# A change to a kernel

A Trainium2 kernel in raw Bass. Each change is traced through the code before it is run; then its result is given, and at the end why.

## The inputs

From the reference program:

~~~python
D_MODEL = 1024
BATCH = 1
SEQ = 512
DEPTH = 2
CTX_LEN = 256
GRID_W = 64
EPS = 1e-6
FOURIER_GROUPS = 4
FOURIER_GD = 64
FOURIER_W = FOURIER_GROUPS * FOURIER_GD
ATT_HEADS = 8
ATT_KV_HEADS = 2
ATT_GROUP = ATT_HEADS // ATT_KV_HEADS
HEAD_DIM = 64
ATT_W = ATT_HEADS * HEAD_DIM
ATT_KV_W = ATT_KV_HEADS * HEAD_DIM
HG_HEADS = 4
HG_DK = 64
HG_DV = 64
HG_W = HG_HEADS * HG_DK
MIX_W = FOURIER_W + ATT_W + HG_W
OFF_FOURIER = 0
OFF_Q = OFF_FOURIER + FOURIER_W
OFF_K = OFF_Q + ATT_W
OFF_V = OFF_K + ATT_KV_W
OFF_FF = OFF_V + ATT_KV_W
OFF_FB = OFF_FF + HG_W
OFF_I = OFF_FB + HG_W
OFF_HQ = OFF_I + HG_W
OFF_G = OFF_HQ + HG_W
PROJ_W = OFF_G + HG_W
D_FF = -(-8 * D_MODEL // (3 * 256)) * 256
ROPE_THETA = 10000.0
Q_BLOCK = 128
HG_CHUNK = 64
N_EVEN = (DEPTH + 1) // 2
N_ODD = DEPTH // 2
D_FF_2 = 2816
NORM_EPS = 1e-6
ATTN_HEADS = 8
ATTN_WIDTH = ATTN_HEADS * HEAD_DIM
ROT_DIM = HEAD_DIM // 4
ROPE_THETA_2 = 500000.0
MOBA_BLOCK = 256
MOBA_TOPK = 3
MOBA_Q_CHUNK = 32
def setup_inputs(seed=0):
    out = dict(first_inputs(seed))
    for name, value in second_inputs(seed + 1).items():
        if name != "x":
            out[name + "_2"] = value
    return out
def setup_inputs(seed=0):
    import zlib
    import numpy as np
    out = dict(_drawn_inputs(seed))
    spreads = {}
    factors = {'q_norm': 8.0,
     'k_norm': 8.0,
     'hg_norm': 4.688,
     'lru_gate_a_b_2': 39.458,
     'lru_gate_x_b_2': 8.0}
    for name, (base, spread) in spreads.items():
        noise = np.random.default_rng([zlib.crc32(name.encode()), seed]).standard_normal(out[name].shape)
        drawn = base * np.exp(spread * noise) if base else spread * noise
        out[name] = __import__('jax').numpy.asarray(drawn.astype(out[name].dtype))
    for name, factor in factors.items():
        out[name] = (out[name] * factor).astype(out[name].dtype)
    return out
~~~

## The kernel

This version passes the check below. Parts that the changes do not touch are left out, as marked.

~~~python
from contextlib import ExitStack
import numpy as np
import concourse.bass as bass
from concourse import mybir
F32 = mybir.dt.float32
F32R = mybir.dt.float32r
U8 = mybir.dt.uint8
ALU = mybir.AluOpType
ACT = mybir.ActivationFunctionType
AX_X = mybir.AxisListType.X
P = 128
D = 1024
NC = D // P
SEQ, CTX = 512, 256
TOK = SEQ + CTX
BANK = 512
DEPTH = 2
HD = 64
DFF = 2816
GROUPS = [8, 8, 6]
PANEL = NC * 2 * P
EPS = 1e-6
MOD = 6 * NC
SH_A, SC_A, G_A, SH_F, SC_F, G_F = (NC * j for j in range(6))
UF, UQ, UK, UV, UFF, UFB, UI, UHQ, UG, UN = 0, 2, 6, 7, 8, 10, 12, 14, 16, 18
LEVELS = 7
SCALE = HD ** -0.5
NEG = -1e30
# ... lines 29 to 38 left out
COL, NCOL = column_map()
class Ticket:
    def __init__(self, sem, c, k=0, i=None):
        self.sem, self.c, self.k, self.i = sem, c, k, i
    def value(self):
        return self.i * self.k + self.c if self.k else self.c
    def at(self, step):
        return Ticket(self.sem, self.c + self.k * step)
class Carry:
    def __init__(self, book):
        self.t, self.stamp = [], None
        book.carries.append(self)
        self.book = book
    def set(self, *t):
        self.t, self.stamp = list(t), self.book.loop
    def add(self, *t):
        if self.stamp is not self.book.loop:
            self.t = []
        self.t, self.stamp = self.t + list(t), self.book.loop
# ... lines 58 to 71 stand in the diff
        final = {c: list(c.t) for c in self.carries if c.stamp is loop}
        for c, t, stamp in before:
# ... lines 74 to 86 stand in the diff
            for e in self.engines:
                e.flush()
        self.loop = None
        for c in self.carries:
            if c.stamp is loop:
# ... lines 92 to 98 stand in the diff
        self.book, self.e, self.sem, self.n, self.known, self.near = book, engine, sem, 0, {}, {}
        self.pending = []
        book.engines.append(self)
    def do(self, op, *args, inc=True, sem=None, **kw):
        if not self.book.dry:
            self.flush(op.__name__ in ("activation", "copy_predicated"))
            ins = op(*args, **kw)
            if sem is not None:
                ins.then_inc(sem, 1)
            elif inc:
                ins.then_inc(self.sem, 1)
        if sem is not None or not inc:
            return None
        self.n += 1
# ... lines 113 to 119 stand in the diff
        for t in tickets:
            if t is None:
                continue
            seen = self.near.get(t.sem) if t.k else self.known.get(t.sem)
            if t.k and (seen is None or seen[0] is not self.book.loop or seen[1] < t.c) or \
                    not t.k and (seen is None or seen < t.c):
                self.pending.append(t)
                if t.k:
                    self.near[t.sem] = (self.book.loop, t.c)
                else:
                    self.known[t.sem] = t.c
    def flush(self, fence=False):
        for t in self.pending:
            self.e.wait_ge(t.sem, t.value())
        if fence and any(t.k for t in self.pending):
            self.e.nop(nofuse=True)
        self.pending = []
    def take(self, carry):
        loop = self.book.loop
        if loop is None or carry.stamp is loop:
            self.wait(*carry.t)
        elif self.book.dry:
            loop["guards"].append((self, carry))
        elif carry in loop["final"]:
            self.wait(*[Ticket(t.sem, t.c - loop["per"][t.sem], loop["per"][t.sem], loop["i"])
                        if t.sem in loop["per"] else t for t in loop["final"][carry]])
        else:
# ... lines 147 to 157 stand in the diff
            return scope.enter_context(nc.sbuf_tensor(name, shape, dt))
        def semaphore(name):
            return stack.enter_context(nc.semaphore(name))
        book = Book(nc)
        T = Engine(book, nc.tensor, semaphore("tensor_done"))
        A = Engine(book, nc.scalar, semaphore("scalar_done"))
        V = Engine(book, nc.vector, semaphore("vector_done"))
        G = Engine(book, nc.gpsimd, semaphore("gpsimd_done"))
        SP = nc.sync
# ... lines 167 to 173 stand in the diff
        WL = [sb(f"WL{s}", [P, NC, 2 * P], F32R) for s in range(2)]
        C = sb("C", [P, NCOL])
# ... lines 176 to 186 stand in the diff
        def load(eng, *pairs):
            sem = semaphore(f"load_{loads[0]}")
            loads[0] += 1
            eng.flush()
            for dst, src in pairs:
                eng.e.dma_start(dst, src).then_inc(sem, 16)
            return Ticket(sem, 16 * len(pairs))
        def col(name, j=0, n=1):
            return C[:, ds(COL[name] + j, n)]
        def everyone(*engines):
            return [Ticket(e.sem, e.n) for e in (engines or (T, A, V, G))]
        for s in range(2):
            SP.dma_start(raw[:, s, :], panels[s]).then_inc(raw_in[s], 16)
        with nc.sync.Fori(1, n_panels // 2) as i:
            for s in range(2):
                SP.wait_ge(low_done, i * 2 + (s - 1))
# ... lines 203 to 208 stand in the diff
        def split(offset=0):
            n = split_n[0] + offset
            loop = book.loop
            k, i = (1, loop["i"]) if loop else (0, None)
            s = n % 2
            A.wait(Ticket(raw_in[s], 16 * (n // 2 + 1), 16 * k, i))
            A.take(used[s])
            A.do(ac.activation, WH[s].rearrange("p k n -> p (k n)"), raw[:, s, :], ACT.Copy, sem=high_done)
# ... lines 217 to 223 stand in the diff
            k2, i = (2, loop["i"]) if loop else (0, None)
            if not last:
# ... lines 226 to 231 stand in the diff
                    T.take(bank[2 + j])
                for k in range(nk):
                    T.wait(*ready(k))
                    for q, (w, x) in enumerate(((WH, XH), (WH, XL), (WL, XH))):
# ... lines 236 to 238 left out
                        if ctx:
                            t = T.do(te.matmul, PS[:, 2 + j, 0:CTX], lhsT, x[:, k, SEQ:TOK], start=st, stop=sp,
                                     inc=sp)
                bank[j].set(t)
                if ctx:
                    bank[2 + j].set(t)
# ... lines 245 to 251 stand in the diff
                    panel(u, nk, rhs, ready, ctx, epilogue, first + u, False)
# ... lines 253 to 260 stand in the diff
                panel(0, nk, rhs, ready, ctx, epilogue, first + 2 * pairs + u, final and u == left - 1)
# ... lines 262 to 290 stand in the diff
            return t
        def normed(XH, XL, ctx, gain, shift, free):
# ... lines 293 to 316 left out
        def split_chunks(XH, XL, src, n, ctx, src_ready, free):
            tickets = []
# ... lines 319 to 325 stand in the diff
                t = A.do(ac.activation, XH[:, c, 0:N], src(c)[:, 0:N], ACT.Copy)
                V.wait(t)
# ... lines 328 to 371 stand in the diff
                XL = sb(f"XL_{tag}", [P, NC, N], F32R, scope)
# ... lines 373 to 385 stand in the diff
                            A.wait(t)
# ... lines 387 to 401 left out
                        V.wait(ta)
# ... lines 403 to 405 left out
                        hid.set(tv)
# ... lines 407 to 431 stand in the diff
                for a, b, q in spans(ctx):
                    t = V.do(ve.scalar_tensor_tensor, X[:, ds(c, 1), a:b], PS[:, ds(2 * q + j, 1), 0:b - a],
# ... lines 434 to 439 stand in the diff
            A.wait(*src_t)
            A.take(c_SQ[0])
# ... lines 442 to 486 left out
        def attend(scope, tag, dest, n_chunks, prep, tiles, K, Vt, v_half, groups, t_kv, t_mask,
# ... lines 488 to 490 left out
            PT = [sb(f"PT{s}_{tag}", [P, TOK], F32, scope) for s in range(2)]
            OT = [sb(f"OT{s}_{tag}", [P, P], F32, scope) for s in range(2)]
# ... lines 493 to 499 stand in the diff
            for grp in range(groups):
                kv_of = (lambda c: grp) if groups > 1 else (lambda c: c)
                def body(i, grp=grp):
# ... lines 503 to 537 left out
                    def turn(x, t_exp):
# ... lines 539 to 559 left out
                        V.take(c_PT[b])
# ... lines 561 to 566 stand in the diff
                        b, nkt = x % 2, nk // P
# ... lines 568 to 580 left out
                        t = V.do(ve.tensor_scalar, OT[ob][:, h * HD:(h + 1) * HD], PS[:, 6, v0:v0 + HD], rinv[b][:],
# ... lines 582 to 605 stand in the diff
            A.wait(*t_dst)
            for j in range(n):
# ... lines 608 to 611 left out
                t = A.do(ac.activation, dst(j), PS[:, b, 0:P], ACT.Copy)
# ... lines 613 to 619 stand in the diff
                Z = sb(f"Z_{l}", [P, 2, SEQ], F32, scope)
                FX = sb(f"FX_{l}", [P, 2, SEQ // P, SEQ], F32, scope)
                FC = sb(f"FC_{l}", [P, 2, CTX // P, CTX], F32, scope)
                G.wait(*t_in)
                t_tab = load(G, (WF[:], w_four[l]), (FX[:], dft_x), (FC[:], dft_c))
# ... lines 625 to 631 stand in the diff
                    T.take(bank[b])
# ... lines 633 to 637 left out
                    t_ab = A.do(ac.activation, AB[:, tt].rearrange("p a b n -> p (a b n)"), PS[:, b, :], ACT.Copy)
# ... lines 639 to 645 stand in the diff
                            t = T.do(te.matmul, PS[:, fc, 0:n], AB[:, a // P + x // 2, fc, x % 2, :],
# ... lines 647 to 659 left out
# ... lines 660 to 666 stand in the diff
                kr = sb(f"kr_{l}", [P, TOK], F32, scope)
# ... lines 668 to 672 left out
                T.wait(t_tab)
                V.wait(t_tab)
# ... lines 675 to 683 left out
                N = TOK if ctx else SEQ
# ... lines 685 to 697 left out
# ... lines 698 to 704 stand in the diff
# ... lines 705 to 764 left out
                N = TOK if ctx else SEQ
# ... lines 766 to 916 left out
                def next_state(d, w):
# ... lines 918 to 934 left out
# ... lines 935 to 948 stand in the diff
                    t = head_norm(O[:, fc, 0:N], O[:, fc, 0:N], N, col("hg_norm", l), c_O.t)
# ... lines 950 to 970 stand in the diff
            outs = semaphore("out_landed")
            A.wait(*wait)
            A.flush()
            ac.dma_start(out, X[:, :, 0:SEQ]).then_inc(outs, 16)
            ac.wait_ge(outs, 16)
        with ExitStack() as first:
            cv = sb("cv", [P, NC, 2], F32, first)
            t = load(A, (cv[:], cvec))
            A.wait(t)
            t_cv = A.do(ac.activation, cv[:], cv[:], ACT.Silu)
# ... lines 981 to 995 stand in the diff
                    U = sb(f"U_{l}", [P, UN, TOK], F32, mixing)
                    with ExitStack() as scope:
                        XH = sb(f"XHp_{l}", [P, NC, TOK], F32R, scope)
# ... lines 999 to 1007 stand in the diff
                                ta = A.do(ac.activation, U[:, ds(c, 1), 0:SEQ], PS[:, j:j + 1, 0:SEQ], ACT.Copy)
                                bank[j].set(ta)
                                if ctx:
                                    V.wait(t)
                                    tv = V.do(ve.tensor_copy, U[:, ds(c, 1), SEQ:TOK], PS[:, 2 + j:3 + j, 0:CTX])
# ... lines 1013 to 1019 stand in the diff
                            gemm((UN - UHQ) // 2, NC, (XH, XL), ready, False, project(False), first=UHQ // 2)
# ... lines 1021 to 1023 left out
                    with ExitStack() as scope:
                        N = TOK if full else SEQ
# ... lines 1026 to 1074 stand in the diff
            with ExitStack() as scope:
                Y = sb(f"Y_{tag}", [P, NC, SEQ], F32, scope)
                c_Y = Carry(book)
                c_Y.set(*everyone())
                def down(c, grp, j, t):
# ... lines 1080 to 1083 left out
                        t = V.do(ve.tensor_copy, y, PS[:, j:j + 1, :])
# ... lines 1085 to 1095 stand in the diff
                KR = sb("KR2", [P, SEQ], F32, scope)
# ... lines 1097 to 1101 left out
                V.wait(t_tab)
# ... lines 1103 to 1111 left out
                attend(scope, "m", lambda c, q0: U[:, ds(c, 1), q0:q0 + P], 4, prep, tiles,
                       lambda kv, h, k0, n: KZ[h][:, k0:k0 + n],
# ... lines 1114 to 1120 stand in the diff
                r_, i_, u_, a_ = ([sb(f"lru_{n}{s}", [P, SEQ], F32, scope) for s in range(2)] for n in "riua")
# ... lines 1122 to 1139 left out
                for c in range(4):
# ... lines 1141 to 1175 left out
                    V.wait(t, t2)
# ... lines 1177 to 1180 left out
                    t = V.do(ve.tensor_tensor, U[:, 4 + c, :], r_[s][:], U[:, 16 + c, :], ALU.mult)
# ... lines 1182 to 1188 stand in the diff
                V.wait(*t_in)
# ... lines 1190 to 1202 left out
                    c_y[s].set(t)
# ... lines 1204 to 1212 stand in the diff
                with ExitStack() as scope:
# ... lines 1214 to 1221 stand in the diff
                    t = attention2(U, everyone())
# ... lines 1223 to 1225 left out
                with ExitStack() as scope:
# ... lines 1227 to 1241 stand in the diff
    for h in range(heads):
        base = (source if source is not None else h) * HD
        for first, w in pairs:
# ... lines 1245 to 1293 left out
    causal = np.where(np.arange(P)[None, :] <= np.arange(P)[:, None], 0, NEG).astype(f)
    return dict(mats=mats, rope1=rope1, rope2=rope2, dft_x=dft(SEQ), dft_c=dft(CTX), masks=masks, causal=causal,
                head_mask=np.repeat(np.eye(2, dtype=f), HD, 0))
# ... lines 1297 to 1307 left out
    both = np.concatenate([gate.reshape(D, DFF // P, P), up.reshape(D, DFF // P, P)], 2).reshape(D, 2 * DFF)
    both = column_panels(both)
    out, at = [], 0
    for nk in GROUPS:
# ... lines 1312 to 1335 left out
    panels = np.concatenate(parts, 0)
    assert len(panels) % 2 == 0, len(panels)
    ada = np.concatenate([column_panels(a["w_ada"][l]) for l in range(DEPTH)], 0)
# ... lines 1339 to 1344 left out
    return dict(xT=xT, cvec=cvec, cols=np.ascontiguousarray(cols), panels=panels, ada_panels=ada, w_four=w_four,
                lru_gates=gates, **tables())
# ... lines 1347 to 1358 left out
~~~

## The check

Each version is built for the chip and then run in the instruction-level simulator with its race detector on. The run must end, and the outputs must be finite and agree with the reference within bounds. A version can fail by a data race, a semaphore race, a deadlock, NaN or inf, wrong values, a read of memory that it has not written, or a refusal by the build. The simulator fills memory that was never written with NaN and refuses most reads of bytes that still belong to an earlier tile. The race detector takes semaphore waits and drains, with what follows from them, as order. Queue order serves between TensorE's matmuls and transposes, except in the row-tile case below; on another engine it does not order a compute instruction's write after an earlier compute instruction's read, whatever the distance. It also counts as data races, when nothing orders them, two engines on one PSUM bank and 32-partition quadrant, reads included; two matmuls from different row tiles of one tiling mode into one bank and quadrant; and two Pool instructions in which different Q7 cores both read or both write the same 16 partitions, the cores being counted from each operand's start partition. A wait on an engine's compute instruction covers its earlier compute instructions. Most reads of SBUF or PSUM bytes last written under another tensor's name are refused, padding included.

## Change 1, to the kernel above

~~~diff
--- before.py
+++ after.py
@@ -58,14 +58,18 @@
 class Book:
     def __init__(self, nc):
         self.nc, self.engines, self.carries, self.loop, self.dry = nc, [], [], None, False
-    def repeat(self, steps, body):
+    def repeat(self, steps, body, peel=False):
         if steps == 1:
             body(0)
             return
+        first = 0
+        if peel:
+            body(0)
+            first = 1
         before = [(c, list(c.t), c.stamp) for c in self.carries]
         base = {e: e.n for e in self.engines}
         known = {e: dict(e.known) for e in self.engines}
-        self.loop, self.dry = {"guards": [], "final": {}, "per": {}, "i": None}, True
+        self.loop, self.dry = {"guards": [], "final": {}, "per": {}, "i": None, "first": first}, True
         loop = self.loop
         body(0)
         per = {e.sem: e.n - base[e] for e in self.engines}
@@ -74,13 +78,15 @@
             c.t, c.stamp = t, stamp
         for e in self.engines:
             e.n, e.known = base[e], known[e]
+        for c, t in final.items():
+            final[c] = [Ticket(x.sem, x.c - per[x.sem] * first) if x.sem in per else x for x in t]
         self.loop, self.dry = None, False
         for engine, carry in loop["guards"]:
             if carry in final:
                 engine.wait(*carry.t)
         for e in self.engines:
             e.flush()
-        with self.nc.Fori(0, steps) as i:
+        with self.nc.Fori(first, steps) as i:
             loop.update(per=per, final=final, i=i)
             self.loop = loop
             body(i)
@@ -92,7 +98,7 @@
                 c.t, c.stamp = [t.at(steps - 1) for t in c.t], None
         for e in self.engines:
             assert e.n == base[e] + per[e.sem]
-            e.n = base[e] + steps * per[e.sem]
+            e.n = base[e] + (steps - first) * per[e.sem]
             e.near = {}
 class Engine:
     def __init__(self, book, engine, sem):
@@ -113,7 +119,8 @@
         loop = self.book.loop
         if loop is None:
             return Ticket(self.sem, self.n)
-        return Ticket(self.sem, self.n, loop["per"].get(self.sem, 0), loop["i"])
+        per = loop["per"].get(self.sem, 0)
+        return Ticket(self.sem, self.n - per * loop["first"], per, loop["i"])
     def wait(self, *tickets):
         if self.book.dry:
             return
@@ -147,11 +154,9 @@
             self.wait(*carry.t)
 def ds(start, n):
     return slice(start, start + n) if isinstance(start, int) else bass.ds(start, n)
-MARKS = []
 def program(nc, xT, cvec, cols, panels, ada_panels, w_four, lru_gates, mats, rope1, rope2, dft_x, dft_c, masks,
-            causal, head_mask, out, dbg=None, stop=None):
-    n_panels = panels.shape[0] if stop is None else \
-        dict(mix0=14, ffn0=48, mix1=62, ffn1=96, b00=130, b01=144, b02=178, b10=212, b11=228)[stop]
+            causal, head_mask, out):
+    n_panels = panels.shape[0]
     stack = ExitStack()
     with stack:
         def sb(name, shape, dt=F32, scope=stack):
@@ -167,7 +172,7 @@
         te, ac, ve, gp = nc.tensor, nc.scalar, nc.vector, nc.gpsimd
         raw_in = [semaphore(f"panel_landed_{s}") for s in range(2)]
         high_done, low_done = semaphore("panel_high"), semaphore("panel_low")
-        ada_in = [semaphore(f"ada_landed_{s}") for s in range(2)]
+        ada_in = [semaphore(f"ada_landed_{s}") for s in range(8)]
         X = sb("X", [P, NC, TOK])
         raw = sb("raw", [P, 2, PANEL])
         WH = [sb(f"WH{s}", [P, NC, 2 * P], F32R) for s in range(2)]
@@ -176,11 +181,14 @@
         M = sb("M", [P, mats.shape[1], P])
         mod = sb("mod", [P, DEPTH, MOD, 2])
         SQ = [sb(f"SQ{s}", [P, TOK]) for s in range(2)]
+        SS = sb("SS", [P, TOK])
         RS = sb("RS", [P, TOK])
+        eps = sb("eps", [P, 1])
+        one = sb("one", [P, 1])
         HM = sb("HM", [P, 2])
         PS = stack.enter_context(nc.psum_tensor("PS", [P, 8, BANK], F32))
         bank = [Carry(book) for _ in range(8)]
-        c_SQ, c_RS, c_X, c_XN = [Carry(book), Carry(book)], Carry(book), Carry(book), Carry(book)
+        c_SQ, c_RS, c_SS, c_X = [Carry(book), Carry(book)], Carry(book), Carry(book), Carry(book)
         ONES, EYE, BO, RQ, D0, D1, R0, R1, R2, DC, DS = (M[:, j, :] for j in range(11))
         stack.enter_context(nc.Block())
         loads = [0]
@@ -203,6 +211,8 @@
                 SP.dma_start(raw[:, s, :], panels[bass.ds(i * 2 + s, 1)].rearrange("a p n -> p (a n)"))\
                     .then_inc(raw_in[s], 16)
         t_const = load(G, (C[:], cols), (M[:], mats), (HM[:], head_mask))
+        t_eps = V.do(ve.memset, eps[:], EPS)
+        t_one = V.do(ve.memset, one[:], 1.0)
         t_cv_x = load(A, (X[:, :, :], xT))
         split_n = [0]
         used = [Carry(book), Carry(book)]
@@ -217,7 +227,7 @@
             V.wait(Ticket(high_done, n + 1, 2 * k, i))
             V.do(ve.tensor_tensor, WL[s].rearrange("p k n -> p (k n)"), raw[:, s, :],
                  WH[s].bitcast(F32).rearrange("p k n -> p (k n)"), ALU.subtract, sem=low_done)
-        def panel(n_local, nk, rhs, ready, ctx, epilogue, p, last):
+        def panel(n_local, nk, rhs, ready, ctx, epilogue, p, last, beside=None):
             n = split_n[0] + n_local
             s = n % 2
             loop = book.loop
@@ -226,6 +236,8 @@
                 split(n_local + 1)
             XH, XL = rhs
             for j in range(2):
+                if beside:
+                    beside(j)
                 T.wait(Ticket(low_done, n + 1, k2, i))
                 T.take(bank[j])
                 if ctx:
@@ -245,7 +257,7 @@
                 if j == 1:
                     used[s].set(t)
                 epilogue(p * 2 + j, j, t)
-        def gemm(n, nk, rhs, ready, ctx, epilogue, final=False, first=0):
+        def gemm(n, nk, rhs, ready, ctx, epilogue, final=False, first=0, beside=None):
             pairs = n // 2 - (1 if final else 0)
             if pairs == 1:
                 for u in range(2):
@@ -253,8 +265,11 @@
             elif pairs > 1:
                 def body(i):
                     for u in range(2):
-                        panel(u, nk, rhs, ready, ctx, epilogue, i * 2 + (first + u), False)
-                book.repeat(pairs, body)
+                        panel(u, nk, rhs, ready, ctx, epilogue, i * 2 + (first + u), False,
+                              (lambda j: beside(i, 2 * u + j)) if beside else None)
+                    if beside:
+                        beside(i, 4)
+                book.repeat(pairs, body, pairs > 2)
             split_n[0] += 2 * pairs
             left = n - 2 * pairs
             for u in range(left):
@@ -262,29 +277,41 @@
                 split_n[0] += 1
         def spans(ctx):
             return [(0, SEQ, 0), (SEQ, TOK, 1)] if ctx else [(0, SEQ, 0)]
-        def mean_square(src, n, ctx):
+        def squares_begin(ctx):
+            V.take(c_SS)
+            c_SS.set(V.do(ve.memset, SS[:, 0:TOK if ctx else SEQ], 0.0))
+        def squares(src, u, ctx, *ready):
             N = TOK if ctx else SEQ
+            A.wait(*ready)
+            A.take(c_SQ[u])
+            t = A.do(ac.activation, SQ[u][:, 0:N].unsqueeze(1), src, ACT.Square)
+            V.wait(t)
+            V.take(c_SS)
+            t2 = V.do(ve.tensor_tensor, SS[:, 0:N], SS[:, 0:N], SQ[u][:, 0:N], ALU.add)
+            c_SQ[u].set(t2)
+            c_SS.set(t2)
+            return t
+        def squares_end(ctx):
+            T.take(c_SS)
             T.take(bank[6])
             T.take(bank[7])
+            for a, b, q in spans(ctx):
+                t = T.do(te.matmul, PS[:, 6 + q, 0:b - a], ONES, SS[:, a:b], start=True, stop=True)
+            c_SS.set(t)
+            inverse_root(6, TOK if ctx else SEQ, t)
+        def mean_square(src, n, ctx):
+            squares_begin(ctx)
+            N = TOK if ctx else SEQ
             for c in range(n):
-                u = c % 2
-                A.take(c_SQ[u])
-                A.take(c_X)
-                t = A.do(ac.activation, SQ[u][:, 0:N], src(c)[:, 0:N], ACT.Square)
-                T.wait(t)
-                for a, b, q in spans(ctx):
-                    t = T.do(te.matmul, PS[:, 6 + q, 0:b - a], ONES, SQ[u][:, a:b], start=c == 0, stop=c == n - 1)
-                c_SQ[u].set(t)
-            inverse_root(6, N, t)
+                squares(src(c)[:, 0:N].unsqueeze(1), c % 2, ctx)
+            squares_end(ctx)
         def inverse_root(b, N, t):
-            V.wait(t)
-            V.take(c_RS)
+            A.wait(t, t_eps)
+            A.take(c_RS)
             flat = PS[:, b:b + 2, :].rearrange("p b n -> p (b n)")
-            t = V.do(ve.tensor_scalar, RS[:, 0:N], flat[:, 0:N], EPS, None, ALU.add)
+            t = A.do(ac.activation, RS[:, 0:N], flat[:, 0:N], ACT.Sqrt, bias=eps[:])
             bank[b].set(t)
             bank[b + 1].set(t)
-            A.wait(t)
-            t = A.do(ac.activation, RS[:, 0:N], RS[:, 0:N], ACT.Sqrt)
             V.wait(t)
             t = V.do(ve.reciprocal, RS[:, 0:N], RS[:, 0:N])
             c_RS.set(t)
@@ -319,7 +346,6 @@
             N = TOK if ctx else SEQ
             A.wait(*free)
             V.wait(*free)
-            mark("split_w_out")
             A.wait(*src_ready)
             V.wait(*src_ready)
             for c in range(n):
@@ -328,44 +354,80 @@
                 tickets.append(V.do(ve.tensor_tensor, XL[:, c, 0:N], src(c)[:, 0:N],
                                     XH[:, c, 0:N].bitcast(F32), ALU.subtract))
             return lambda k: [tickets[k]]
-        def modulation(l, cv, t_cv):
-            scope = ExitStack()
-            ada_raw = sb(f"ada_raw_{l}", [P, 2, NC, 2 * P], F32, scope)
-            A.wait(*everyone())
-            def body(i):
-                for s in range(2):
-                    loop = book.loop
-                    k, it = (16, loop["i"]) if loop else (0, None)
-                    A.take(c_ada[s])
-                    if not book.dry:
-                        A.flush()
-                        ac.dma_start(ada_raw[:, s, :, :].rearrange("p k n -> p (k n)"),
-                                     ada_panels[bass.ds(i * 2 + (l * MOD // 2 + s), 1)]
-                                     .rearrange("a p n -> p (a n)")).then_inc(ada_in[s], 16)
-                    T.wait(Ticket(ada_in[s], 16 * (l * MOD // 4 + 1), k, it))
-                    T.wait(t_cv)
-                    T.take(bank[4 + s])
-                    for j in range(2):
-                        for k_ in range(NC):
-                            t = T.do(te.matmul, PS[:, 4 + s, j * 2:j * 2 + 2], ada_raw[:, s, k_, j * P:(j + 1) * P],
-                                     cv[:, k_, :], start=k_ == 0, stop=k_ == NC - 1, inc=k_ == NC - 1 and j == 1)
-                    c_ada[s].set(t)
-                    V.wait(t)
-                    V.wait(t_const)
-                    bias = C[:, ds(i * 4 + (COL["b_ada"] + l * MOD + 2 * s), 2)].unsqueeze(2).broadcast_to([P, 2, 2])
-                    t = V.do(ve.tensor_tensor, mod[:, l, ds(i * 4 + 2 * s, 2), :],
-                             PS[:, 4 + s, 0:4].rearrange("p (a b) -> p a b", a=2), bias, ALU.add)
-                    bank[4 + s].set(t)
-            book.repeat(MOD // 4, body)
-            t = Ticket(V.sem, V.n)
-            V.wait(t)
-            for sc in (SC_A, SC_F):
-                t = V.do(ve.tensor_scalar, mod[:, l, sc:sc + NC, :], mod[:, l, sc:sc + NC, :], 1.0, None, ALU.add)
+        def modulation_buffers(tag, n, scope):
+            ring = sb(f"ada_{tag}", [P, n, NC, 2 * P], F32, scope)
+            AD[:] = [sb(f"AD{s}_{tag}", [P, 2, 2 * P], F32, scope) for s in range(2)]
+            for s in range(2):
+                c_ada[s].set(*everyone())
+                c_AD[s].set(*everyone())
+            return ring
+        def modulation_fetch(ring, slot, n):
+            G.take(c_ada[slot])
+            if not book.dry:
+                G.flush()
+                gp.dma_start(ring[:, slot].rearrange("p k n -> p (k n)"),
+                             ada_panels[ds(n, 1)].rearrange("a p n -> p (a n)")).then_inc(ada_in[slot], 16)
+        def modulation_terms(ring, slot, landed, both=True):
+            s = slot % 2
+            V.wait(landed, t_cv)
+            V.take(c_AD[s])
+            t = None
+            for k in range(NC):
+                V.wait(t)
+                for q in range(2 if both else 1):
+                    if k == 0:
+                        t = V.do(ve.tensor_scalar, AD[s][:, q, :], ring[:, slot, 0, :], cv[:, 0, q:q + 1], None,
+                                 ALU.mult)
+                    else:
+                        t = V.do(ve.scalar_tensor_tensor, AD[s][:, q, :], ring[:, slot, k, :], cv[:, k, q:q + 1],
+                                 AD[s][:, q, :], ALU.mult, ALU.add)
+            c_ada[slot].set(t)
+            c_AD[s].set(t)
+            return t
+        def modulation_sum(slot, l, p, terms, both=True):
+            s = slot % 2
+            b = 4 + s
+            T.wait(terms, t_one)
+            T.take(bank[b])
+            for j in range(2):
+                for q in range(2 if both else 1):
+                    t = T.do(te.matmul, PS[:, b, 2 * j + q:2 * j + q + 1], AD[s][:, q, j * P:(j + 1) * P], one[:],
+                             start=True, stop=True, inc=j == 1 and q == both)
+            c_AD[s].set(t)
+            V.wait(t, t_const)
+            n = 2 if both else 1
+            bias = C[:, ds(p * 2 + (COL["b_ada"] + l * MOD), 2)].unsqueeze(2).broadcast_to([P, 2, n])
+            t = V.do(ve.tensor_tensor, mod[:, l, ds(p * 2, 2), 0:n],
+                     PS[:, b, 0:4].rearrange("p (a b) -> p a b", a=2)[:, :, 0:n], bias, ALU.add)
+            bank[b].set(t)
+        def one_plus(l, sc):
+            t = V.do(ve.tensor_scalar, mod[:, l, sc:sc + NC, :], mod[:, l, sc:sc + NC, :], 1.0, None, ALU.add)
             A.wait(t)
             V.wait(t)
-            scope.close()
-        c_ada = [Carry(book), Carry(book)]
-        def ffn(tag, ctx, gain, shift, down, final=False):
+        def modulation_beside(ring, l, first, rounds, pairs, both=True):
+            n0 = ada_count[0]
+            ada_count[0] += rounds * pairs
+            plan = {1: ("F0 F1", "V0", "V1 S0", "", "S1"), 2: ("F0 F1", "V0 F2", "V1 S0 F3", "S1 V2 V3", "S2 S3")}
+            terms = {}
+            def beside(i, x):
+                loop = book.loop
+                for what in plan[rounds][x].split():
+                    m = int(what[1])
+                    p = i * (2 * rounds) + (first + m)
+                    if what[0] == "F":
+                        modulation_fetch(ring, m % 2, p + l * (MOD // 2))
+                    elif what[0] == "V":
+                        k, it = (16 * rounds, loop["i"]) if loop else (0, None)
+                        landed = 16 * (n0 + m // 2 + 1 + (0 if loop else i * rounds))
+                        terms[m] = modulation_terms(ring, m % 2, Ticket(ada_in[m % 2], landed, k, it), both)
+                    else:
+                        modulation_sum(m % 2, l, p, terms[m], both)
+            return beside
+        c_ada = [Carry(book) for _ in range(8)]
+        c_AD = [Carry(book) for _ in range(2)]
+        AD = []
+        ada_count = [0]
+        def ffn(tag, ctx, gain, shift, down, begin, final=False, ada=None):
             N = TOK if ctx else SEQ
             with ExitStack() as scope:
                 XH = sb(f"XH_{tag}", [P, NC, N], F32R, scope)
@@ -373,13 +435,11 @@
                 HH = sb(f"HH_{tag}", [P, NC, N], F32R, scope)
                 HL = sb(f"HL_{tag}", [P, NC, N], F32R, scope)
                 GA = [sb(f"GA{s}_{tag}", [P, N], F32, scope) for s in range(1)]
-                mark("ffn " + tag)
-                mean_square(lambda c: X[:, c, :], NC, ctx)
-                mark(" normed")
+                squares_end(ctx)
+                begin()
                 ready = normed(XH, XL, ctx, gain, shift, everyone())
                 c_GA, c_hid = Carry(book), Carry(book)
                 for g, nk in enumerate(GROUPS):
-                    mark(" gu")
                     hid = Carry(book)
                     def gate_up(c, j, t, hid=hid):
                         if j == 0:
@@ -407,25 +467,27 @@
                     def c_of(c):
                         return half[0]
                     half = [0]
-                    panel_epilogue(nk, (XH, XL), ready, ctx, gate_up, half)
+                    panel_epilogue(nk, (XH, XL), ready, ctx, gate_up, half, ada(scope, g) if ada else None)
                     t_hid = hid.t
                     def ready_h(k, nk=nk, t_hid=t_hid):
                         return t_hid if k == nk - 1 else [Ticket(V.sem, t_hid[0].c - per_chunk(ctx))]
-                    mark(" down")
                     gemm(NC // 2, nk, (HH, HL), ready_h, ctx, lambda c, j, t, g=g: down(c, g, j, t),
                          final=final and g == len(GROUPS) - 1)
                 return everyone()
         def per_chunk(ctx):
             return 3 if ctx else 2
-        def panel_epilogue(nk, rhs, ready, ctx, gate_up, half):
+        def panel_epilogue(nk, rhs, ready, ctx, gate_up, half, beside):
             pairs = nk // 2
             def body(i):
                 for u in range(2):
                     half[0] = i * 2 + u
-                    panel(u, NC, rhs, ready, ctx, gate_up, 0, False)
-            book.repeat(pairs, body)
+                    panel(u, NC, rhs, ready, ctx, gate_up, 0, False,
+                          (lambda j: beside(i, 2 * u + j)) if beside else None)
+                if beside:
+                    beside(i, 4)
+            book.repeat(pairs, body, True)
             split_n[0] += nk
-        def add_to_x(l, g_col, ctx):
+        def add_to_x(l, g_col, ctx, sum_group, sum_ctx):
             def down(c, g, j, t):
                 V.wait(t)
                 V.take(c_X)
@@ -434,6 +496,8 @@
                              mod[:, l, ds(c + g_col, 1), q:q + 1].rearrange("p a b -> p (a b)"),
                              X[:, ds(c, 1), a:b], ALU.mult, ALU.add)
                     bank[2 * q + j].set(t)
+                if g == sum_group:
+                    t = squares(X[:, ds(c, 1), 0:TOK if sum_ctx else SEQ], j, sum_ctx, t)
                 c_X.set(t)
             return down
         def head_norm(dst, src, N, gain, src_t):
@@ -493,7 +557,7 @@
             nmax = [sb(f"nmax{s}_{tag}", [P, 1], F32, scope) for s in range(2)]
             rsum = [sb(f"rsum{s}_{tag}", [P, 1], F32, scope) for s in range(2)]
             rinv = [sb(f"rinv{s}_{tag}", [P, 1], F32, scope) for s in range(2)]
-            c_QR, c_U = Carry(book), Carry(book)
+            c_QR = Carry(book)
             c_PB, c_PT, c_OT = ([Carry(book), Carry(book)] for _ in range(3))
             c_nm, c_rs = ([Carry(book), Carry(book)] for _ in range(2))
             steps = [(q0, k0, nk, dm, h) for q0, k0, nk, dm in tiles for h in range(2)]
@@ -561,6 +625,7 @@
                         done.append(V.do(ve.tensor_copy, PT[b][:, half:nk], PS[:, 5, 0:nk - half]))
                         bank[5].set(done[-1])
                         V.wait(t_exp)
+                        V.take(c_rs[b])
                         return done, V.do(ve.reciprocal, rinv[b][:], rsum[b][:])
                     def values(x, turned):
                         q0, k0, nk, dm, h = steps[x]
@@ -582,24 +647,26 @@
                                  None, ALU.mult)
                         c_rs[b].set(t)
                         bank[6].set(t)
-                        if h == 1:
-                            T.wait(t)
-                            T.take(bank[7])
-                            t = T.do(te.transpose, PS[:, 7, 0:P], OT[ob][:, :], EYE)
-                            c_OT[ob].set(t)
-                            A.wait(t)
-                            t = A.do(ac.activation, dest(c, q0), PS[:, 7, 0:P].unsqueeze(1), ACT.Copy)
-                            bank[7].set(t)
-                            c_U.set(t)
+                        return (ob, q0, t) if h == 1 else None
+                    def turn_back(ob, q0, t):
+                        T.wait(t)
+                        T.take(bank[7])
+                        t = T.do(te.transpose, PS[:, 7, 0:P], OT[ob][:, :], EYE)
+                        c_OT[ob].set(t)
+                        A.wait(t)
+                        t = A.do(ac.activation, dest(c, q0), PS[:, 7, 0:P].unsqueeze(1), ACT.Copy)
+                        bank[7].set(t)
                     n = len(steps)
-                    exps, turns = {}, {}
+                    exps, turns, back = {}, {}, None
                     for x in range(-2, n):
                         if x + 2 < n:
                             exps[x + 2] = scores(x + 2)
                         if 0 <= x + 1 < n:
                             turns[x + 1] = turn(x + 1, exps[x + 1])
-                        if x >= 0:
-                            values(x, turns[x])
+                        if back:
+                            turn_back(*back)
+                        back = values(x, turns[x]) if x >= 0 else None
+                    turn_back(*back)
                 book.repeat(n_chunks // groups, body)
         def token_major(dst, src, n, t_src, t_dst):
             T.wait(*t_src)
@@ -613,7 +680,6 @@
                 bank[b].set(t)
             return t
         def fourier(l, U, ctx, t_in):
-            mark("AB")
             with ExitStack() as scope:
                 AB = sb(f"AB_{l}", [P, TOK // P, 2, 2, P], F32, scope)
                 WF = sb(f"WF_{l}", [P, 2, 2 * P], F32, scope)
@@ -625,7 +691,6 @@
                 T.wait(*t_in)
                 A.wait(*t_in)
                 V.wait(*t_in)
-                T.wait(t_tab)
                 t_ab = None
                 for tt in range((TOK if ctx else SEQ) // P):
                     b = 4 + tt % 2
@@ -639,7 +704,7 @@
                     bank[b].set(t_ab)
                 for a, n, tab in ((0, SEQ, FX), (SEQ, CTX, FC))[:2 if ctx else 1]:
                     nt = n // P
-                    T.wait(t_ab)
+                    T.wait(t_ab, t_tab)
                     for fc in range(2):
                         T.take(bank[fc])
                         for x in range(2 * nt):
@@ -660,7 +725,6 @@
                     V.wait(t)
             return everyone()
         def attention1(l, U, ctx, t_in):
-            mark("rope_")
             with ExitStack() as scope:
                 tab = sb(f"rope_{l}", [P, 2, TOK], F32, scope)
                 KK = [[sb(f"KK{kv}{h}_{l}", [P, TOK], F32, scope) for h in range(2)] for kv in range(2)]
@@ -698,7 +762,6 @@
             return everyone()
         def hgrn(l, U, ctx, t_in):
             NT = TOK // P
-            mark("cum")
             with ExitStack() as scope:
                 cum = sb(f"cum_{l}", [P, 2, 2, TOK], F32, scope)
                 E = [sb(f"E{d}_{l}", [P, LEVELS + 2, 2, P], F32, scope) for d in range(2)]
@@ -935,14 +998,12 @@
                     c_el[d].set(t)
                     bank[4 + d].set(t)
                 nx, nctx = SEQ // P, CTX // P
-                mark("hg steps")
                 def ctx_body(i):
                     pair((i + nx, i * -1 + (NT - 1)), ctx)
                 def x_body(i):
                     pair((i, i * -1 + (nx - 1)), True)
                 book.repeat(nctx, ctx_body)
                 book.repeat(nx, x_body)
-                mark("hg read")
                 A.wait(*c_O.t)
                 for fc in range(2):
                     t_g = A.do(ac.activation, U[:, UG + fc, 0:N], U[:, UG + fc, 0:N], ACT.Silu)
@@ -950,21 +1011,6 @@
                     V.wait(t, t_g)
                     V.do(ve.tensor_tensor, U[:, 6 + fc, 0:N], O[:, fc, 0:N], U[:, UG + fc, 0:N], ALU.mult)
             return everyone()
-        def mark(name):
-            if dbg is not None:
-                import re
-                m = re.search(r"(\d+)", str(nc.get_next_instruction_name()))
-                MARKS.append((int(m[1]), name))
-        def checkpoint(name):
-            if dbg is not None and name in dbg:
-                sem = semaphore("dbg_" + name)
-                t = everyone()
-                G.wait(*t)
-                G.flush()
-                gp.dma_start(dbg[name], X[:, :, :]).then_inc(sem, 16)
-                for e in (T, A, V, G):
-                    e.wait(Ticket(sem, 16))
-            return stop == name
         def finish(wait):
             for e in (T, V, G):
                 e.flush()
@@ -981,15 +1027,33 @@
             A.wait(t_cv_x, t_const)
             V.wait(t_cv_x, t_const)
             T.wait(t_const)
-            mean_square(lambda c: X[:, c, :], NC, True)
-            mark("mod0")
-            modulation(0, cv, t_cv)
+            with ExitStack() as scope:
+                ring = modulation_buffers("start", 8, scope)
+                for s in range(8):
+                    modulation_fetch(ring, s, s)
+                mean_square(lambda c: X[:, c, :], NC, True)
+                terms = {}
+                for s in range(9):
+                    if s < 8:
+                        terms[s] = modulation_terms(ring, s, Ticket(ada_in[s], 16))
+                    if s:
+                        modulation_sum(s - 1, 0, s - 1, terms[s - 1])
+                V.wait(Ticket(V.sem, V.n))
+                one_plus(0, SC_A)
+                ada_count[0] = 1
+            def ada_in_ffn(scope, g):
+                if g == 0:
+                    ada_ring.append(modulation_buffers("ffn", 2, scope))
+                    return modulation_beside(ada_ring[0], 1, 0, 1, 4)
+                return modulation_beside(ada_ring[0], 1, 8, 2, 4, False) if g == 1 else None
+            ada_ring = []
             split(0)
             for l in range(DEPTH):
                 full = l < DEPTH - 1
                 if l:
-                    mark("mod1")
-                    modulation(l, cv, t_cv)
+                    V.wait(Ticket(V.sem, V.n))
+                    one_plus(l, SC_A)
+                    one_plus(l, SC_F)
                 def gain_of(j, l=l):
                     return lambda c, q: mod[:, l, j + c, q:q + 1]
                 with ExitStack() as mixing:
@@ -999,9 +1063,8 @@
                         XL = sb(f"XLp_{l}", [P, NC, TOK], F32R, scope)
                         free = everyone()
                         if l:
-                            mean_square(lambda c: X[:, c, :], NC, True)
+                            squares_end(True)
                         ready = normed(XH, XL, True, gain_of(SC_A), gain_of(SH_A), free)
-                        mark("win")
                         def project(ctx):
                             def epilogue(c, j, t):
                                 A.wait(t)
@@ -1013,7 +1076,10 @@
                                     bank[2 + j].set(tv)
                             return epilogue
                         if full:
-                            gemm(UN // 2, NC, (XH, XL), ready, True, project(True))
+                            ring = modulation_buffers("win", 2, scope)
+                            gemm(UN // 2, NC, (XH, XL), ready, True, project(True),
+                                 beside=modulation_beside(ring, 0, 8, 2, 4))
+                            one_plus(0, SC_F)
                         else:
                             gemm(UK // 2, NC, (XH, XL), ready, False, project(False))
                             gemm((UHQ - UK) // 2, NC, (XH, XL), ready, True, project(True), first=UK // 2)
@@ -1026,49 +1092,63 @@
                         XH = sb(f"XHo_{l}", [P, NC, N], F32R, scope)
                         XL = sb(f"XLo_{l}", [P, NC, N], F32R, scope)
                         ready = split_chunks(XH, XL, lambda c: U[:, c, :], NC, full, t, t)
-                        add = add_to_x(l, G_A, full)
+                        add = add_to_x(l, G_A, full, 0, full)
+                        squares_begin(full)
                         gemm(NC // 2, NC, (XH, XL), ready, full, lambda c, j, t: add(c, 0, j, t))
-                if checkpoint(f"mix{l}"):
-                    finish(everyone())
-                    return
-                ffn(f"f{l}", full, gain_of(SC_F), gain_of(SH_F), add_to_x(l, G_F, full))
-                if checkpoint(f"ffn{l}"):
-                    finish(everyone())
-                    return
-            mean_square(lambda c: X[:, c, :], NC, False)
+                ffn(f"f{l}", full, gain_of(SC_F), gain_of(SH_F),
+                    add_to_x(l, G_F, full, len(GROUPS) - 1, full), lambda full=full: squares_begin(full),
+                    ada=ada_in_ffn if l == 0 else None)
+            squares_end(False)
+            squares_begin(False)
             V.take(c_RS)
             V.take(c_X)
             for c in range(NC):
                 t = V.do(ve.scalar_tensor_tensor, X[:, c, 0:SEQ], X[:, c, 0:SEQ], col("final", c), RS[:, 0:SEQ],
                          ALU.mult, ALU.mult)
+                t_sq = squares(X[:, c:c + 1, 0:SEQ], c % 2, False, t)
             c_RS.add(t)
-            c_X.set(t)
-        def post_norm(src, g, half, ready):
-            mark("post")
+            c_X.set(t, t_sq)
+        YS = [sb(f"YS{s}", [P, SEQ]) for s in range(2)]
+        c_YS = [Carry(book), Carry(book)]
+        for y in c_YS:
+            y.set(*everyone())
+        def post_norm(src, g, half, ready, more):
             A.wait(*ready)
             V.wait(*ready)
-            mean_square(src, NC, False)
-            V.take(c_RS)
+            squares_end(False)
+            if more:
+                squares_begin(False)
             t = V.do(ve.tensor_scalar, col("post", g * NC, NC), col("post", g * NC, NC), 0.5 if half else 1.0, None,
                      ALU.mult)
             V.wait(t)
             V.take(c_X)
+            V.take(c_RS)
+            t_sq = None
+            t = scaled(0, src, g)
             for c in range(NC):
-                u = c % 2
-                V.take(c_SQ[u])
-                t = V.do(ve.scalar_tensor_tensor, SQ[u][:, 0:SEQ], src(c)[:, 0:SEQ], col("post", g * NC + c),
-                         RS[:, 0:SEQ], ALU.mult, ALU.mult)
+                t_next = scaled(c + 1, src, g) if c + 1 < NC else None
                 V.wait(t)
-                t = V.do(ve.tensor_tensor, X[:, c, 0:SEQ], X[:, c, 0:SEQ], SQ[u][:, 0:SEQ], ALU.add)
-                c_SQ[u].set(t)
-            c_RS.add(t)
-            c_X.set(t)
+                t = V.do(ve.tensor_tensor, X[:, c, 0:SEQ], X[:, c, 0:SEQ], YS[c % 2][:], ALU.add)
+                c_YS[c % 2].set(t)
+                if more:
+                    t_sq = squares(X[:, c:c + 1, 0:SEQ], c % 2, False, t)
+                t_x, t = t, t_next
+            c_RS.add(t_x)
+            c_X.set(t_x, t_sq)
+            out_ready.append(t_x)
+        def scaled(c, src, g):
+            V.take(c_YS[c % 2])
+            return V.do(ve.scalar_tensor_tensor, YS[c % 2][:], src(c)[:, 0:SEQ], col("post", g * NC + c),
+                        RS[:, 0:SEQ], ALU.mult, ALU.mult)
+        out_ready = []
         def pre_gain(g):
             return lambda c, q: col("pre", g * NC + c)
-        def store(dst, evict=True):
+        def store(dst, summed=False):
             def epilogue(c, j, t):
                 A.wait(t)
                 ta = A.do(ac.activation, dst(c), PS[:, j:j + 1, :], ACT.Copy)
+                if summed:
+                    ta = squares(PS[:, j:j + 1, :], j, False, t)
                 bank[j].set(ta)
             return epilogue
         def ffn2(tag, g, final=False):
@@ -1085,11 +1165,12 @@
                     else:
                         t = V.do(ve.tensor_tensor, y, PS[:, j:j + 1, :], y, ALU.add)
                     bank[j].set(t)
+                    if grp == len(GROUPS) - 1:
+                        squares(y, j, False, t)
                     c_Y.set(t)
-                ffn(tag, False, pre_gain(g), None, down, final)
-                post_norm(lambda c: Y[:, c, :], g, True, c_Y.t)
+                ffn(tag, False, pre_gain(g), None, down, lambda: squares_begin(False), final)
+                post_norm(lambda c: Y[:, c, :], g, True, c_Y.t, not final)
         def attention2(U, t_in):
-            mark("rope2_t")
             with ExitStack() as scope:
                 tab = sb("rope2_t", [P, 2, SEQ], F32, scope)
                 cm = sb("cm", [P, P], F32, scope)
@@ -1114,7 +1195,6 @@
                        lambda c, kt: VT[:, kt, ds(c * P, P)], lambda kv, h: h, 1, [t_v], t_tab, cm[:])
             return everyone()
         def lru(U, t_in):
-            mark("WG")
             with ExitStack() as scope:
                 WG = sb("WG", [P, 2, 4, P], F32, scope)
                 xc = [sb(f"xc{s}", [P, SEQ], F32, scope) for s in range(2)]
@@ -1182,7 +1262,6 @@
                     c_u[s].set(t)
             return everyone()
         def short_conv(U, t_in):
-            mark("y =")
             with ExitStack() as scope:
                 y = [sb(f"y{s}", [P, SEQ], F32, scope) for s in range(2)]
                 c_y = [Carry(book), Carry(book)]
@@ -1204,9 +1283,6 @@
             return everyone()
         for l in range(DEPTH):
             ffn2(f"a{l}", 3 * l)
-            if checkpoint(f"b{l}0"):
-                finish(everyone())
-                return
             n_in = (20, 24)[l]
             with ExitStack() as mixing:
                 U = sb(f"U2_{l}", [P, n_in, SEQ], F32, mixing)
@@ -1214,8 +1290,7 @@
                     XH = sb(f"XHq_{l}", [P, NC, SEQ], F32R, scope)
                     XL = sb(f"XLq_{l}", [P, NC, SEQ], F32R, scope)
                     free = everyone()
-                    mark("win")
-                    mean_square(lambda c: X[:, c, :], NC, False)
+                    squares_end(False)
                     ready = normed(XH, XL, False, pre_gain(3 * l + 1), None, free)
                     gemm(n_in // 2, NC, (XH, XL), ready, False, store(lambda c: U[:, ds(c, 1), :]))
                 if l == 0:
@@ -1227,15 +1302,10 @@
                     XH = sb(f"XHr_{l}", [P, NC, SEQ], F32R, scope)
                     XL = sb(f"XLr_{l}", [P, NC, SEQ], F32R, scope)
                     ready = split_chunks(XH, XL, lambda c: U[:, c, :], NC, False, t, t)
-                    gemm(NC // 2, NC, (XH, XL), ready, False, store(lambda c: U[:, ds(c + 8, 1), :]))
-                    post_norm(lambda c: U[:, 8 + c, :], 3 * l + 1, False, everyone())
-            if checkpoint(f"b{l}1"):
-                finish(everyone())
-                return
+                    squares_begin(False)
+                    gemm(NC // 2, NC, (XH, XL), ready, False, store(lambda c: U[:, ds(c + 8, 1), :], True))
+                    post_norm(lambda c: U[:, 8 + c, :], 3 * l + 1, False, everyone(), True)
             ffn2(f"b{l}", 3 * l + 2, final=l == DEPTH - 1)
-            if checkpoint(f"b{l}2"):
-                finish(everyone())
-                return
         finish(everyone())
 def rotation(pairs, heads=2, source=None):
     m = np.zeros((P, P), np.float32)
~~~

### Trace

1. The hunks, in order.
 - `Book.repeat` gains `peel`: trip 0 is straight code, then `Fori(first, steps)`. Tickets shift by `per * first`.
 - `program` drops `dbg`, `stop` and the marks.
 - `ada_in` goes from 2 to 8 semaphores. New buffers are `SS`, `eps` and `one`; the new carry is `c_SS`.
 - `panel`, `gemm` and `panel_epilogue` gain `beside`.
 - `mean_square` becomes `squares_begin`, `squares` and `squares_end` (`SS`, banks 6 and 7); `inverse_root` uses a bias pointer.
 - `modulation` becomes `modulation_buffers/fetch/terms/sum/beside` (rings, `AD`, banks 4 and 5) plus `one_plus`.
 - `ffn` takes `begin` and `ada`. `add_to_x`, `store` and the down epilogues add squares.
 - `attend` postpones `turn_back`. `fourier` moves its wait on `t_tab`.
 - `post_norm` uses the new `YS` buffers.

2. Do tickets stay right under `peel`? Take 4 steps with per = p, and base b after the peeled trip. A ticket in the loop has c = n - p and value i*p + n - p. At i = 1 that is n, and at i = 3 it is n + 2p. The dry pass sees per = 0, so `final` holds n and is then lowered by p. `take` subtracts p once more, so trip 2 names trip 1. After the loop, `t.at(steps - 1)` gives n + 2p, and `e.n` is b + 3p. These agree.

3. Do the panel semaphores agree? `split` uses the real i with 16 per trip and `split_n` unchanged inside. Trip 0 waits for 16*(n//2+1), and i = 1 waits 16 more. `low_done` moves by 2 per trip. This closes at `split_n[0] += 2 * pairs`, which counts all trips.

4. Do the modulation panel indices cover each layer? The start does panels 0 to 7, which are SH_A and SC_A. The projection has 9 panels, so 4 pairs; `first` = 8 with 4 panels per trip gives 8–11, 12–15, 16–19 and 20–23. In layer 0's ffn, group 0 does layer 1's panels 0–7, and group 1 does 8–23 with `both=False`. All 24 are fetched.

5. Are the `ada_in` counts right? Slots 0 and 1 stand at 16 after the start, and `ada_count` is 1. In the projection, m = 0 waits for 32 and m = 2 for 48; at i = 1 these become 64 and 80. Each slot gets two DMAs per trip. F2 goes out only after `G.take(c_ada[slot])` on V0's last read, which itself followed the landing. Two DMAs on one slot are thus never in flight together. The next rounds start from 9 and 13, matching 1 + 8 and 9 + 4. This closes.

6. Can `AD` be overwritten early? V2 takes `c_AD[0]`, set by S0's matmul in the slot before; V3 follows S1. The chain over k has `V.wait(t)`, one of the cures that the Trainium skill's VectorE page gives for a same-engine read after write. The four matmuls in bank 4 or 5 each use `start=True` on a separate column and do not accumulate further. With `both=False`, `q == both` is 0 == False, so the last matmul still increments. This closes.

7. Do the sums of squares race? `squares` waits on its source's producer, and V waits on the square before adding into `SS`. `c_SS` orders the additions and the final TensorE read. In `store`, `ta` becomes the ticket of the second ACT read of the PSUM bank, which covers the earlier copy. In `add_to_x`, the returned square ticket follows X's writer, and `c_X` holds it for the next writer. `inverse_root` moves the PSUM read to ACT and sets both banks to that ticket. No unordered access shows.

8. Does `both=False` leave a read without a writer? The write is `mod[:, l, ds(p * 2, 2), 0:n]` with n = 1, so for layer 1 chunks 16–47 column 1 is not written. At l = 1, `one_plus(l, SC_F)` executes `V.do(ve.tensor_scalar, mod[:, l, sc:sc + NC, :], mod[:, l, sc:sc + NC, :], 1.0, None, ALU.add)` over chunks 32–39 and both columns. The printed allocation `mod = sb("mod", [P, DEPTH, MOD, 2])` is followed by no memset of it. Column 1 there is read unwritten: a fault at run time, although later use with `spans(False)` needs only column 0.

9. Does the ffn ring fit? `ada_in_ffn` calls `modulation_buffers("ffn", 2, scope)` inside layer 0's ffn, where N = 768 and `XH`, `XL`, `HH`, `HL` are all live. Bytes per partition:
 - `X` is 8*768*4 = 24576. `raw` is 2*2048*4 = 16384. `WH` is 16384 and `WL` is 16384. Subtotal 73728.
 - `M` has at least the 11 matrices named from it: 11*128*4 = 5632. Subtotal 79360.
 - `mod` is 2*48*2*4 = 768. `SQ` is 2*3072 = 6144. `SS` and `RS` are 6144. `HM`, `eps` and `one` are 16, and `cv` is 64. Subtotal 92496.
 - The four ffn operands are 4*24576 = 98304 and `GA` is 3072. Subtotal 193872.
 - The ring is 2*8*256*4 = 16384 and `AD` is 2*2*256*4 = 4096. Total 214352, before `C`.

10. What is the limit? The Trainium skill's SBUF page gives 224 KiB active and about 208 KiB usable after the 16 KiB of descriptor scratch: 229376 - 16384 = 212992 bytes. The total exceeds it by 1360. `C` adds to that: `b_ada` alone is 96 columns (384 bytes), and the `pre` and `post` gains are 96 more. Without the ring, `AD`, `SS`, `eps` and `one`, the same moment needs 214352 - 20480 - 3072 - 8 = 190792 plus `C`, which fits, so this does not contradict the passing code.

11. Could anything counted be free by then? `U` and the mixing scopes are closed before `ffn` and were not counted. The start ring was closed with its scope and was not counted. `YS` is allocated after the layers and was not counted. `cv` is still live because `modulation_terms` reads it. `raw`, `WH` and `WL` feed the gate panels running beside the ring, and `HH` and `HL` are entered before `ada(scope, g)`. Nothing in the sum can be dropped.

12. Remaining places. In `attend`, `turn_back` for h == 1 is issued after the next scores and turns, and the last by `turn_back(*back)`. Bank 7 goes through `T.take(bank[7])`, and `V.take(c_rs[b])` protects `rinv`. `fourier` still waits for `t_tab` before TensorE uses `FX` and `FC`; `WF`'s consumer lies in left-out lines. `YS` alternates through `c_YS`, with X's squares kept in `c_X`.

13. Two faults stand. The unwritten column of `mod` would be met in the run at the start of layer 1. The space overflow in layer 0's ffn is met earlier, when the kernel is built. Its margin is small and rests on the skill's rounded figure of about 208 KiB, so the read of unwritten memory is the next candidate. The forecast is a refusal by the build for lack of SBUF space.

Verdict before the run: the build refuses it (chance of passing: 14 in 100).

### Result

The version read memory that it had not written, or went out of bounds.

~~~text
RuntimeError: Attempt to read data for sbuf tensor mod (id: 14) accessed memory that's partially uninitialized
~~~

## Trying a fix

Step 8 found this fault. The message names `mod`, and "partially uninitialized" fits `one_plus(l, SC_F)` at l = 1: chunks 32 to 39 have column 0 written and column 1 skipped by `both=False`. The repair narrows that one read to column 0.

~~~diff
--- before.py
+++ after.py
@@ -401,6 +401,6 @@
                      PS[:, b, 0:4].rearrange("p (a b) -> p a b", a=2)[:, :, 0:n], bias, ALU.add)
             bank[b].set(t)
-        def one_plus(l, sc):
-            t = V.do(ve.tensor_scalar, mod[:, l, sc:sc + NC, :], mod[:, l, sc:sc + NC, :], 1.0, None, ALU.add)
+        def one_plus(l, sc, n=2):
+            t = V.do(ve.tensor_scalar, mod[:, l, sc:sc + NC, 0:n], mod[:, l, sc:sc + NC, 0:n], 1.0, None, ALU.add)
             A.wait(t)
             V.wait(t)
@@ -1054,5 +1054,5 @@
                     V.wait(Ticket(V.sem, V.n))
                     one_plus(l, SC_A)
-                    one_plus(l, SC_F)
+                    one_plus(l, SC_F, 1)
                 def gain_of(j, l=l):
                     return lambda c, q: mod[:, l, j + c, q:q + 1]
~~~

Layer 1 now touches only the written column of chunks 32 to 39, and its ffn, run with `full` false, needs only that one. Both columns of `SC_A` are still written and raised for the context projection. The instruction count and the space stay the same. The risk is a second fault in code the run had not reached: the new sums of squares, `YS` or the postponed `turn_back` in layer 1 and after it. Chance of passing: 77 in 100.

The patched version passed the check.

The run confirms that narrowing layer 1's `SC_F` operation removes the refused read; it does not show what a chip would do, as the patched version was not run on one. The patch removes the refused read without adding a wait or giving up an overlap or part of the change. Column 1 of chunks 32 to 39 stays unwritten in layer 1, and no later read of it was refused. The removed work therefore fed no output, so the patch leaves the results as they were and quiets only the check. The other printed calls of `one_plus` cover chunks written in both columns, so no further place needs mending.

## Why change 1 failed

The deciding rule is the check's refusal to read unwritten memory, used or not. Before the change, one addition wrote both columns for all of `MOD`, so the full-width increment was safe.

On a chip (not run) the operation would add 1.0 to leftover values in column 1. Layer 1's ffn and `add_to_x` use only q = 0. Likely only the checker objects; part of `normed` is left out.

The trace in hindsight. Step 8 was right: it quoted the read and named the unwritten column. Steps 10 and 13 went wrong. Step 10 turned the SBUF page's "about 208 KiB usable" into a hard limit of 212992 bytes and found 214352 bytes plus `C`, an excess of 1360. The sum recounts correctly, but the run reached a read of `mod`, so the build accepted the allocations. The approximate figure, taken as an exact limit, disagrees with this build; no printed line gives the allocator's limit.

The patched version has the same allocations and passed, so the named space fault is no fault there.

Step 13 noted that the margin rested on a rounded figure, yet ranked it above a certain fault. What the code already showed was enough: `0:n` with n = 1 in `modulation_sum`, against `:` in `one_plus`. That should have led over an excess of about 0.6 percent, before `C`, against an approximate limit.

To carry over. When a change narrows what a producer writes, as `both=False` does to `mod`, check every later read of that buffer, a read-modify-write included, for the old width, even where the result in the extra column is never used. A small space excess over a limit quoted only approximately, where no printed line gives the allocator's limit, should not outrank a certain unwritten read.
